# A change to a kernel

A Trainium2 kernel in raw Bass. Each change is traced through the code before it is run; then its result is given, and at the end why.

## The inputs

From the reference program:

~~~python
D_MODEL = 1024
BATCH = 1
SEQ = 1024
DEPTH = 1
CTX_LEN = 256
GRID_W = 64
DN_HEADS = 8
DN_HEAD_DIM = 128
DN_WIDTH = DN_HEADS * DN_HEAD_DIM
DN_CONV = 4
CHUNK = 64
LRU_WIDTH = 1024
LRU_BLOCKS = 16
LRU_BLOCK_DIM = LRU_WIDTH // LRU_BLOCKS
LRU_CONV = 4
LRU_C = 8.0
N_DIRS = 2
N_BRANCH = 2
D_FF = 4 * D_MODEL
FFN_CONV = 3
EPS = 1e-6
IN_SIZES = (DN_WIDTH, DN_WIDTH, DN_WIDTH, DN_WIDTH, N_DIRS * DN_HEADS, N_DIRS * DN_HEADS,
            LRU_WIDTH, LRU_WIDTH, N_BRANCH * D_MODEL)
D_IN = sum(IN_SIZES)
kernel_name = "hybrid_deltanet_rglru_convffn_dit"
~~~

The reference program's inputs, by name, type and shape:

~~~text
x: float32 [1, 1024, 1024]
c: float32 [1, 1024]
ctx: float32 [1, 256, 1024]
c_ctx: float32 [1024]
w_ada: float32 [1, 1024, 6144]
b_ada: float32 [1, 6144]
g_pre_mix: float32 [1, 1024]
g_post_mix: float32 [1, 1024]
g_pre_ffn: float32 [1, 1024]
g_post_ffn: float32 [1, 1024]
w_in: float32 [1, 1024, 8224]
b_merge: float32 [1, 2048]
dn_conv: float32 [1, 4, 3072]
dn_a_log: float32 [1, 2, 8]
dn_dt_bias: float32 [1, 2, 8]
dn_onorm: float32 [1, 128]
lru_conv: float32 [1, 4, 1024]
lru_conv_b: float32 [1, 1024]
lru_w_rg: float32 [1, 2, 16, 64, 64]
lru_b_rg: float32 [1, 2, 1024]
lru_w_ig: float32 [1, 2, 16, 64, 64]
lru_b_ig: float32 [1, 2, 1024]
lru_lambda: float32 [1, 2, 1024]
w_branch_dn: float32 [1, 1024, 1024]
w_branch_lru: float32 [1, 1024, 1024]
w_out: float32 [1, 1024, 1024]
w_up: float32 [1, 1024, 8192]
ffn_dw: float32 [1, 3, 3, 4096]
ffn_dw_b: float32 [1, 4096]
w_down: float32 [1, 4096, 1024]
~~~

## The kernel

This version passes the check below. Parts that the changes do not touch are left out, as marked.

~~~python
from contextlib import ExitStack
import concourse.bass as bass
from concourse import mybir
F32 = mybir.dt.float32
F32R = mybir.dt.float32r
BF16 = mybir.dt.bfloat16
ALU = mybir.AluOpType
ACT = mybir.ActivationFunctionType
AX_X = mybir.AxisListType.X
P = 128
D = 1024
KT = D // P
N_CTX = 256
SEQ = 1024
T = N_CTX + SEQ
# ... lines 16 to 22 left out
FF_TILES = D_FF // P
GRID_W = 64
ROWS = SEQ // GRID_W
# ... lines 26 to 28 left out
SEG_ALL = [(0, 256), (256, 512), (768, 512)]
SEG_LAT = [(256, 512), (768, 512)]
# ... lines 31 to 47 left out
def norm_and_modulate(nc, sh, io):
    with ExitStack() as ctx:
        sb = lambda n, s, d=F32: ctx.enter_context(nc.sbuf_tensor(n, s, d))
# ... lines 51 to 70 left out
        m_ok = sem("a_m_ready")
        vec_ok = sem("a_vectors_ready")
        sq_ok = sem("a_squares_ready")
# ... lines 74 to 100 left out
        def _(e):
# ... lines 102 to 104 left out
            with e.Fori(0, 2) as i:
                for s in range(2):
                    e.wait_ge(ada_used, i * 2 + s + 1)
                    e.dma_start(ada_w[:, s], ada[:, :, bass.ds(i * 1024 + s * 512, 512)]).then_inc(ada_in[s], 16)
        @block.scalar
        def _(e):
# ... lines 111 to 116 left out
            for t in range(NCH):
                if t:
                    e.wait_ge(sq_ok, t)
                e.activation(sq_junk[:], tok[:, t, :], ACT.Square, accum_out=ss[:, t:t + 1]).then_inc(sq_ok, 1)
            e.wait_ge(sq_ok, NCH)
            e.wait_ge(consts, 6)
            e.activation(rms[:], ss[:], ACT.Sqrt, bias=sh.eps[:, 0:1], scale=1.0 / D).then_inc(rms_ok, 1)
# ... lines 124 to 138 left out
        def _(e):
# ... lines 140 to 145 left out
            with e.Fori(0, 2) as i:
                for s in range(2):
                    e.wait_ge(ada_in[s], i * 16 + 16)
                    for b in range(4):
                        for k in range(KT):
                            mm = e.matmul(ps_m[:, bass.ds(i * 16 + s * 8 + b * 2, 2)], ada_w[:, s, k, b * P:b * P + P],
# ... lines 152 to 165 left out
        def _(e):
# ... lines 167 to 178 left out
            e.tensor_tensor(sh.m[:, 0:2 * KT], ps_m[:, 0:4 * KT].rearrange("p (n s) -> p n s", s=2),
                            sh.par[:, PB_ADA:PB_ADA + 2 * KT].unsqueeze(2).broadcast_to([P, 2 * KT, 2]), ALU.add).then_inc(m_ok, 1)
            e.wait_ge(m_ok, 1)
            m = sh.m
            for s in range(2):
                e.scalar_tensor_tensor(out=sh.pre_mix[:, s, :], in0=m[:, KT:2 * KT, s], scalar=1.0,
                                       in1=sh.par[:, P_PRE_MIX:P_PRE_MIX + KT], op0=ALU.add, op1=ALU.mult).then_inc(vec_ok, 1)
# ... lines 186 to 238 left out
def decay_gates(nc, sh, io):
    with ExitStack() as ctx:
        sb = lambda n, s, d=F32: ctx.enter_context(nc.sbuf_tensor(n, s, d))
# ... lines 242 to 251 left out
        up = sb("g_up", [32, T])
# ... lines 253 to 313 left out
        def _(e):
# ... lines 315 to 323 left out
            e.tensor_scalar(x[:], ab[:], dt_b[:, 0:1], None, ALU.add).then_inc(dve, 1)
            e.wait_ge(act, 2)
            e.tensor_scalar(up[:], em[:], 1.0, None, ALU.add).then_inc(dve, 1)
            e.wait_ge(dve, 5)
            e.reciprocal(rec[:], up[:]).then_inc(dve, 1)
            e.scalar_tensor_tensor(out=em[:], in0=up[:], scalar=-1.0, in1=em[:], op0=ALU.add, op1=ALU.subtract).then_inc(dve, 1)
# ... lines 330 to 333 left out
            e.tensor_tensor(ln[:], ln[:], em[:], ALU.add).then_inc(dve, 1)
            e.wait_ge(dve, 9)
            e.scalar_tensor_tensor(out=x[:], in0=x[:], scalar=0.0, in1=ln[:], op0=ALU.max, op1=ALU.add).then_inc(dve, 1)
# ... lines 337 to 361 left out
        def _(e):
# ... lines 363 to 367 left out
            e.activation(ln[:], up[:], ACT.Ln).then_inc(act, 1)
# ... lines 369 to 374 left out
            for d in range(2):
                e.activation(sh.eg_tot[:, :, d * 8:d * 8 + 8], ps_c[:, 160 + d * 80:240 + d * 80].rearrange("p (c h) -> p c h", c=NCH), ACT.Exp)
# ... lines 377 to 382 stand in the diff
def batch_chunks(ib):
    back = sorted(BWD_ORDER[2 * ib:2 * ib + 2])
    return [(0, 2 * ib), (0, 2 * ib + 1), (1, back[0]), (1, back[1])]
def deltanet(nc, sh, io):
    with ExitStack() as ctx:
        sb = lambda n, s, d=F32: ctx.enter_context(nc.sbuf_tensor(n, s, d))
        bank = lambda n: ctx.enter_context(nc.psum_tensor(n, [P, 512], F32))
        sem = sh.sem
        PADN = N_CTX + SEQ + 6
        CVN = PADN - 3
        LAT0 = N_CTX + 3
        LINE = ((0, 0, N_CTX), (LAT0, N_CTX, SEQ))
# ... lines 395 to 402 left out
        zs = sb("d_zs", [P, SEQ])
# ... lines 404 to 433 left out
        nsq, nln, nex, nrm = (sem(f"d_norm_{x}") for x in ("sq", "ln", "exp", "ok"))
# ... lines 435 to 441 left out
        osq, oln, oex, orow, y_ok, y_out = (sem(f"d_{x}") for x in ("osq", "oln", "oex", "orow", "y_ok", "y_out"))
# ... lines 443 to 448 left out
        FIRST_GROUPS = [(j, t0, tn) for j in range(3) for t0, tn in SEG_ALL]
        GROUPS = [(j, t0, tn) for j in range(4) for t0, tn in (SEG_LAT if j == 2 else SEG_ALL)]
        Z_ONLY = [(2, t0, tn) for t0, tn in SEG_LAT]
        N_FIRST, N_GROUPS = len(FIRST_GROUPS), len(GROUPS)
        def group_number(h, g):
            return g if h is None else h * N_GROUPS + (g + N_FIRST)
        K, V, Z, Q = range(4)
        def misc_number(h, name):
            first = ["kn0", "kn1", "kn2", "rows0"]
            turn = ["kr1", "kr2", "vr1", "vr2", "qn0", "qn1", "qn2", "kq1", "kq2", "kn0", "kn1", "kn2", "kq3", "kq4",
                    "rows0", "y0", "y1"]
            if h is None:
                return first.index(name)
# ... lines 462 to 471 stand in the diff
                wait(e, w_split[slot], job)
                e.dma_start(raw[:, slot], w_in[:, :, col]).then_inc(w_in_ok[slot], 16)
            def spread_g(hh, ib, n):
                wait(e, dd_ok, n)
                for d, c in (batch_chunks(ib)[0], batch_chunks(ib)[2]):
                    row = sh.grow_d[bass.ds(hh + d * HEADS, 1), c * P:c * P + 2 * P]
                    e.dma_start(rbt[:, 2 * d:2 * d + 2, :].rearrange("p c n -> p (c n)"), row.broadcast_to([P, 2 * P])).then_inc(rb_in, 16)
            def load_k(hh, part):
                lo, hi = ((0, N_CTX), (N_CTX, T))[part]
                src = sh.k_scratch[bass.ds(hh, 1), :, lo:hi].rearrange("o p n -> (o p) n")
                e.dma_start(kt[:, lo:hi], src).then_inc((kta_in, ktb_in)[part], 16)
            cols = lambda base, h, ahead: bass.ds(h * P + (base + ahead * P), P)
# ... lines 484 to 492 left out
            def turn(h, more):
                for b in range(5):
                    if b < 3:
                        spread_g(h, b + 2, h * 5 + b + 2)
                    elif more:
                        spread_g(h + 1, b - 3, h * 5 + b + 2)
                    if more and b < 4:
                        slot, job, col = ((1, h * 2 + 2, cols(COL_V, h, 1)), (0, h * 2 + 2, cols(COL_Z, h, 0)),
                                          (1, h * 2 + 3, cols(COL_Q, h, 1)), (0, h * 2 + 3, cols(COL_K, h, 2)))[b]
                        weights(slot, job, col)
                    elif b == 0:
                        weights(0, h * 2 + 2, cols(COL_Z, h, 0))
                    if more and b == 3:
                        e.wait_ge(k_out, h * 32 + 64)
                        e.wait_ge(ks_ps, h * NCH + 4)
                        load_k(h + 1, 0)
                    if more and b == 4:
                        e.wait_ge(ks_ps, h * NCH + NCH)
                        load_k(h + 1, 1)
            with e.Fori(0, LAST) as h:
                turn(h, True)
            turn(LAST, False)
        @block.gpsimd
        def _(e):
            e.memset(pad[:], 0.0).then_inc(pad0, 1)
            e.sem_inc(y_out, 16)
# ... lines 519 to 526 left out
            def square(conv_no, norm_no):
# ... lines 528 to 548 left out
            def key_decay(h, s):
# ... lines 550 to 552 left out
                for d, c in enumerate((FWD_ORDER[s], BWD_ORDER[s])):
                    k = e.tensor_tensor(kd[:, s % 2, d], krow[:, c], sh.k_decay[:, c, bass.ds(h + d * 8, 1)].broadcast_to([P, P]),
                                        ALU.mult)
                k.then_inc(kd_ok, 1)
            def batch(h, b, more):
                n = h * 5 + b + 1
                inv = more or b < 4
                for i in range(SUBSTEPS):
# ... lines 561 to 570 left out
                    if (b, i) == (0, 8):
                        e.wait_ge(y_out, h * 16 + 16)
                        square(h * 3 + 2, h * 2 + 1)
                    if more and (b, i) == (1, 14):
                        square(h * 3 + 3, h * 2 + 2)
# ... lines 576 to 589 left out
            square(0, 0)
# ... lines 591 to 594 left out
            with e.Fori(0, LAST) as h:
# ... lines 596 to 600 left out
        def _(e):
# ... lines 602 to 637 left out
            def add_identity_product(bank, sign, of, first=True):
                e.matmul(bank[:], sh.ident_r[:, sign], of[:].rearrange("p c n -> p (c n)"), start=first, stop=False)
# ... lines 640 to 663 left out
            def newton_r(n):
# ... lines 665 to 670 left out
                add_identity_product(ps_x, 1, tt, first=False)
# ... lines 672 to 797 left out
        def _(e):
            e.sem_inc(o_step, 32)
            def tap(conv_no, j, hh, t, evacuated, cv_free=None):
# ... lines 801 to 809 left out
                e.scalar_tensor_tensor(out=cv[:], in0=pad[:, t:t + CVN], scalar=w, in1=cv[:], op0=ALU.mult,
                                       op1=ALU.add).then_inc(conv_ok if t == W_CONV - 1 else conv_step, 1)
# ... lines 812 to 831 left out
            def first_u(n):
                e.wait_ge(am_ok, n * 7 + 1)
                wait(e, uf_ps, n)
                e.tensor_tensor(ut[:], am[:, 0].bitcast(F32), sh.ident[:].unsqueeze(1).broadcast_to([P, 4, P]),
                                ALU.add).then_inc(u1_ok, 1)
            def add_t(n, l):
                e.wait_ge(t_ps, n * 6 + l)
                e.tensor_tensor(tt[:], tt[:].bitcast(F32), of4(ps_t), ALU.add).then_inc(tt_ok, 1)
# ... lines 840 to 860 left out
            def outputs(h, s):
# ... lines 862 to 866 left out
                for d, c in enumerate((FWD_ORDER[s], BWD_ORDER[s])):
# ... lines 868 to 871 left out
                    else:
                        e.scalar_tensor_tensor(out=oc, in0=of4(ps_o)[:, d], scalar=g, in1=oc, op0=ALU.mult,
                                               op1=ALU.add).then_inc(o_step, 1)
                for d, c in enumerate((FWD_ORDER[s], BWD_ORDER[s])):
                    oc = o[:, c - CTX_CH]
                    e.wait_ge(o_step, o0 + 1 + d)
                    e.tensor_tensor(oc, oc, of4(ps_o)[:, d + 2], ALU.add).then_inc(o_step, 1)
# ... lines 879 to 921 left out
            def head_output(h):
# ... lines 923 to 927 left out
                e.tensor_reduce(oss[:], sqv, AX_X, ALU.add).then_inc(osq, 1)
# ... lines 929 to 955 left out
        def _(e):
            e.wait_ge(pad0, 1)
            def evacuate(h, g, groups, is_z, pad_free):
                _, t0, tn = groups[g]
                e.wait_ge(mm_ok, group_number(h, g) + 1)
                if is_z:
                    e.activation(zs[:, t0 - N_CTX:t0 - N_CTX + tn], ps_d[g % 2][:, 0:tn], ACT.Silu).then_inc(evac, 1)
                    return
                if pad_free is not None:
                    wait(e, conv_ok, pad_free)
                c0 = t0 + PAD_LEFT if t0 < N_CTX else t0 + PAD_LEFT + 3
                e.activation(pad[:, c0:c0 + tn], ps_d[g % 2][:, 0:tn], ACT.Copy).then_inc(evac, 1)
# ... lines 968 to 1065 left out
            def head_output(h):
# ... lines 1067 to 1071 left out
                e.dma_start(sh.y_dn[bass.ds(h, 1)].rearrange("o p n -> (o p) n"), nt[:, 0:SEQ]).then_inc(y_out, 16)
            for g in range(3):
                evacuate(None, g, FIRST_GROUPS, False, 0)
            silu(0, None)
            for g in range(3, 6):
                evacuate(None, g, FIRST_GROUPS, False, 1)
# ... lines 1078 to 1082 left out
            for g in range(6, 9):
                evacuate(None, g, FIRST_GROUPS, False, 2)
# ... lines 1085 to 1093 left out
            with e.Fori(0, LAST) as h:
# ... lines 1095 to 1100 left out
            e.wait_ge(y_out, 16 + 16 * HEADS)
def rg_lru(nc, sh, io):
    with ExitStack() as ctx:
        sb = lambda n, s, d=F32: ctx.enter_context(nc.sbuf_tensor(n, s, d))
        sem = sh.sem
        PADN = N_CTX + SEQ + 6
# ... lines 1107 to 1117 left out
        gy = sb("l_gy", [P, SEQ])
        gm = sb("l_gm", [P, 2, SEQ])
        y = sb("l_y", [P, SEQ])
# ... lines 1121 to 1131 left out
        a_ok, th_ok, a2_ok, m_ok, sq_ok, ix_ok, in_ok, h_ok, y_step, y_out, g_out = (
            sem(f"l_{x}") for x in ("a_ok", "tanh_ok", "a2_ok", "m_ok", "sqrt_ok", "ix_ok", "inp_ok", "h_ok", "y_step",
                                    "y_out", "g_done"))
# ... lines 1135 to 1138 left out
        JOBS, GROUPS, GATES = len(jobs), len(groups), 12
        w_in = weight_view(io["w_in"][0])
        @block.sync
        def _(e):
            e.wait_ge(zero, 2)
            with e.Fori(0, KT) as m:
                for j, (col, _) in enumerate(jobs):
                    e.wait_ge(w_split, m * JOBS + j + 1)
                    e.dma_start(raw[:, j % 2], w_in[:, :, bass.ds(m * P + col, P)]).then_inc(w_in_ok[j % 2], 16)
                    if j == 0:
                        e.wait_ge(gate_ps, m * GATES + GATES)
                        for g, name in enumerate(("lru_w_rg", "lru_w_ig")):
                            for b in range(2):
                                src = io[name][0][:, bass.ds(m * 2 + b, 1)].rearrange("d o i j -> (o i) d j")
                                e.dma_start(wg[64 * b:64 * b + 64, 2 * g:2 * g + 2, 64 * b:64 * b + 64], src).then_inc(wg_in, 16)
        @block.gpsimd
        def _(e):
# ... lines 1156 to 1158 left out
            def split(m, j):
                e.wait_ge(w_in_ok[j % 2], m * 32 + 16 * (j // 2) + 16)
                e.wait_ge(mm_ok, m * GROUPS + (7, 9, 12, 14)[j])
# ... lines 1162 to 1171 left out
            with e.Fori(0, KT) as m:
# ... lines 1173 to 1176 left out
        def _(e):
            def project(m, g):
# ... lines 1179 to 1181 left out
                e.wait_ge(evac, m * GROUPS + g + 7)
# ... lines 1183 to 1189 left out
            with e.Fori(0, KT) as m:
# ... lines 1191 to 1200 left out
                for g in range(7, GROUPS):
                    project(m, g)
                e.wait_ge(ada_in, m * 16 + 16)
                for b in range(4):
                    for k in range(KT):
                        mm = e.matmul(ps_m[:, bass.ds(m * 8 + b * 2, 2)], ada_w[:, k, b * P:b * P + P], sh.silu_c[:, k, :],
# ... lines 1207 to 1209 left out
        def _(e):
            e.sem_inc(mm_ok, GROUPS)
            e.sem_inc(evac, GROUPS)
# ... lines 1213 to 1217 left out
            e.tensor_scalar(lam[:, 2], lam[:, 1], 1.0, None, ALU.add).then_inc(lam_v, 1)
            e.wait_ge(lam_v, 2)
            e.reciprocal(lam[:, 4], lam[:, 2]).then_inc(lam_v, 1)
            e.scalar_tensor_tensor(out=lam[:, 1], in0=lam[:, 2], scalar=-1.0, in1=lam[:, 1], op0=ALU.add,
# ... lines 1222 to 1227 left out
            e.tensor_tensor(lam[:, 3], lam[:, 3], lam[:, 1], ALU.add).then_inc(lam_v, 1)
            e.wait_ge(lam_v, 6)
            e.scalar_tensor_tensor(out=lam[:, 0], in0=lam[:, 0], scalar=0.0, in1=lam[:, 3], op0=ALU.max,
                                   op1=ALU.add).then_inc(lam_v, 1)
# ... lines 1232 to 1234 left out
            def conv(m):
                e.wait_ge(evac, m * GROUPS + 3 + GROUPS)
                w = lambda t: sh.par[:, bass.ds(m + P_LRU_CONV + t * KT, 1)]
                b = sh.par[:, bass.ds(m + P_LRU_CONV_B, 1)]
                for i, (c0, t0, tn) in enumerate(((0, 0, N_CTX), (N_CTX + 3, N_CTX, SEQ))):
                    x = xc[:, t0:t0 + tn]
                    e.tensor_scalar(x, pad[:, c0:c0 + tn], w(0), b, ALU.mult, ALU.add).then_inc(conv_step, 1)
                    for t in range(1, W_CONV):
                        e.wait_ge(conv_step, m * 6 + 3 * i + t)
                        e.scalar_tensor_tensor(out=x, in0=pad[:, c0 + t:c0 + t + tn], scalar=w(t), in1=x, op0=ALU.mult,
                                               op1=ALU.add).then_inc(xc_ok if t == W_CONV - 1 else conv_step, 1)
            def scans(m):
                for d in range(2):
                    e.wait_ge(a2_ok, m * 2 + d + 1)
                    e.wait_ge(th_ok, m * 2 + d + 1)
                    e.scalar_tensor_tensor(out=q[:, d], in0=q[:, d], scalar=1.0, in1=r[:, d], op0=ALU.add,
                                           op1=ALU.mult).then_inc(m_ok, 1)
                for d in range(2):
                    e.wait_ge(sq_ok, m * 2 + d + 1)
# ... lines 1254 to 1256 left out
                    if d == 0:
                        e.tensor_tensor_scan(r[:, 0], a[:, 0], ig[:, 0], 0.0, ALU.mult, ALU.add).then_inc(h_ok, 1)
                    else:
                        back = lambda x, lo, hi: x[:, 1, hi - 1:(lo - 1 if lo else None):-1]
                        e.tensor_tensor_scan(back(r, 0, N_CTX), back(a, 0, N_CTX), back(ig, 0, N_CTX), 0.0, ALU.mult,
                                             ALU.add).then_inc(h_ok, 1)
                        e.wait_ge(h_ok, m * 3 + 2)
                        e.tensor_tensor_scan(back(r, N_CTX, T), back(a, N_CTX, T), back(ig, N_CTX, T), r[:, 1, 0:1],
                                             ALU.mult, ALU.add).then_inc(h_ok, 1)
                e.wait_ge(h_ok, m * 3 + 3)
                e.wait_ge(y_out, m * 16 + 16)
                e.tensor_tensor(y[:], r[:, 0, N_CTX:T], r[:, 1, N_CTX:T], ALU.add).then_inc(y_step, 1)
                e.wait_ge(y_step, m * 2 + 1)
                e.tensor_tensor(y[:], y[:], gy[:], ALU.mult).then_inc(y_step, 1)
            e.sem_inc(y_out, 16)
            with e.Fori(0, KT) as m:
# ... lines 1273 to 1275 left out
            e.tensor_tensor(sh.m[:, 2 * KT:], ps_m[:, 0:8 * KT].rearrange("p (n s) -> p n s", s=2),
                            sh.par[:, PB_ADA + 2 * KT:PB_ADA + 6 * KT].unsqueeze(2).broadcast_to([P, 4 * KT, 2]),
                            ALU.add).then_inc(m_done, 1)
# ... lines 1279 to 1281 left out
            e.scalar_tensor_tensor(out=sh.pre_ffn[:], in0=sh.m[:, 4 * KT:5 * KT, 0], scalar=1.0,
                                   in1=sh.par[:, P_PRE_FFN:P_PRE_FFN + KT], op0=ALU.add, op1=ALU.mult).then_inc(m_done, 1)
# ... lines 1284 to 1286 left out
        def _(e):
# ... lines 1288 to 1297 left out
            def evacuate(m, g):
                j, t0, tn = groups[g]
                e.wait_ge(mm_ok, m * GROUPS + g + 1 + GROUPS)
                src = ps_d[g % 3][:, 0:tn]
                if j == 0:
                    c0 = t0 + PAD_LEFT if t0 < N_CTX else t0 + PAD_LEFT + 3
                    e.activation(pad[:, c0:c0 + tn], src, ACT.Copy).then_inc(evac, 1)
                elif j == 1:
                    e.activation(gy[:, t0 - N_CTX:t0 - N_CTX + tn], src, ACT.Gelu_apprx_tanh).then_inc(evac, 1)
                else:
                    if t0 == N_CTX:
                        e.wait_ge(g_out[j - 2], m * 16 + 16)
                    e.activation(gm[:, j - 2, t0 - N_CTX:t0 - N_CTX + tn], src, ACT.Sigmoid,
                                 bias=cols[:, 2 + j:3 + j]).then_inc(evac, 1)
            e.sem_inc(ada_used, 1)
# ... lines 1313 to 1319 stand in the diff
                                (6, of_tile(rows, 64, 96))):
                    src = src[:, :, bass.ds(m, 1)]
                    e.activation(cols[:, c0:c0 + src.shape[1]].unsqueeze(2), src, ACT.Copy).then_inc(cols_ok, 1)
# ... lines 1323 to 1331 stand in the diff
                n = 0
                for g, dst in enumerate((r, r, ig, ig)):
                    d = g % 2
                    for t0, tn in SEG_ALL:
                        e.wait_ge(gate_ps, m * GATES + n + 1 + GATES)
                        e.activation(dst[:, d, t0:t0 + tn], ps_g[n % 4][:, 0:tn], ACT.Sigmoid,
                                     bias=cols[:, g:g + 1]).then_inc(gate_ok, 1)
                        n += 1
                for d in range(2):
# ... lines 1341 to 1355 stand in the diff
class WeightStream:
    def __init__(self, nc, sh, ctx, tag, slots):
        sb = lambda n, d: ctx.enter_context(nc.sbuf_tensor(f"{tag}_{n}", [P, slots, KT, P], d))
# ... lines 1359 to 1369 left out
def merge(nc, sh, io):
    with ExitStack() as ctx:
        sb = lambda n, s, d=F32: ctx.enter_context(nc.sbuf_tensor(n, s, d))
        sem = sh.sem
        w = WeightStream(nc, sh, ctx, "m", 2)
# ... lines 1375 to 1381 stand in the diff
        ps = [ctx.enter_context(nc.psum_tensor(f"m_ps{i}", [P, 512], F32)) for i in range(4)]
        ps_s = ctx.enter_context(nc.psum_tensor("m_ps_s", [P, 2, 512], F32))
# ... lines 1384 to 1386 left out
        tok_in, v_hi_ok, v_lo_ok, mm_ok, evac, part, gates_used = (
            sem(f"m_{x}") for x in ("tok_in", "v_hi_ok", "v_lo_ok", "mm_ok", "evac", "part", "gates_used"))
        sq_ok, sacc_ok, sum_ps, ln_ok, rs_ok, xt_ps, t_ok, h_ok, ut_ok = (
            sem(f"m_{x}") for x in ("sq_ok", "sacc_ok", "sum_ps", "ln_ok", "rs_ok", "xt_ps", "t_ok", "h_ok", "ut_ok"))
        block = ctx.enter_context(nc.Block())
        weights = [weight_view(io[n][0]) for n in ("w_branch_dn", "w_branch_lru", "w_out")]
        h2 = sh.h2
        @block.sync
        def _(e):
            for b in range(3):
                if b < 2:
                    for k in range(KT):
# ... lines 1399 to 1401 left out
                        e.dma_start(stage[:, k % 2], (sh.y_dn, sh.y_lru)[b][k]).then_inc(y_in[k % 2], 16)
                with e.Fori(0, KT // 2) as i:
                    for s in range(2):
                        e.wait_ge(w.split[s], i + b * KT // 2 + 1)
                        e.dma_start(w.raw[:, s], weights[b][:, :, bass.ds(i * 2 * P + s * P, P)]).then_inc(w.loaded[s], 16)
                        if b < 2:
                            e.wait_ge(gates_used, i * 2 + b * KT + s + 1)
                            e.dma_start(gate[:, s], sh.gates[bass.ds(i * 2 + b * KT + s, 1)].rearrange("o p n -> (o p) n")).then_inc(g_in[s], 16)
        @block.gpsimd
        def _(e):
# ... lines 1412 to 1416 left out
            for b in range(3):
                with e.Fori(0, KT // 2) as i:
# ... lines 1419 to 1424 stand in the diff
                with e.Fori(0, KT // 2) as i:
                    for s in range(2):
                        e.wait_ge(w.split[s], i + b * KT // 2 + 2)
                        for t in range(2):
# ... lines 1429 to 1431 left out
                            for k in range(KT):
                                if g == 0:
                                    e.wait_ge(v_lo_ok, b * KT + k + 1)
                                for wt, v in ((w.hi, sh.v_hi), (w.lo, sh.v_hi), (w.hi, sh.v_lo)):
                                    mm = e.matmul(ps[g][:], wt[:, s, k], v[:, k, t * 512:t * 512 + 512],
                                                  start=(n == 0), stop=(n == 3 * KT - 1))
# ... lines 1438 to 1444 stand in the diff
                    mm = e.matmul(ps_s[:, t], sh.ones[:], sacc[:, t * 512:t * 512 + 512], start=True, stop=True)
                mm.then_inc(sum_ps, 1)
# ... lines 1447 to 1457 left out
        def _(e):
# ... lines 1459 to 1462 left out
            for b in range(2):
                for k in range(KT):
                    split_lo(b * KT + k, stage[:, k % 2])
                with e.Fori(0, KT // 2) as i:
                    for s in range(2):
                        e.wait_ge(g_in[s], i * 16 + b * 64 + 16)
                        for t in range(2):
                            g = 2 * s + t
                            e.wait_ge(mm_ok, i * 4 + b * 16 + g + 1 + 4)
                            dst = h2[:, bass.ds(i * 2 + s, 1), t * 512:t * 512 + 512].rearrange("p o n -> p (o n)")
# ... lines 1473 to 1475 left out
                            else:
                                e.tensor_tensor(tmp[:, t], ps[g][:], gt, ALU.mult).then_inc(evac, 1)
                                e.wait_ge(evac, i * 4 + 16 + g + 1 + 4)
                                e.tensor_tensor(dst, dst, tmp[:, t], ALU.add).then_inc(part, 1)
                        if b == 0:
                            e.wait_ge(evac, i * 4 + 2 * s + 2 + 4)
                        else:
                            e.wait_ge(part, i * 4 + 2 * s + 2)
                        e.sem_inc(gates_used, 1)
            for k in range(KT):
                split_lo(2 * KT + k, h2[:, k])
            for k in range(KT):
# ... lines 1488 to 1496 stand in the diff
                                       op0=ALU.mult, op1=ALU.mult).then_inc(t_ok, 1)
                e.wait_ge(t_ok, k + 1)
# ... lines 1499 to 1511 stand in the diff
                if k >= 2:
                    e.wait_ge(v_lo_ok, 3 * KT + k - 1)
                e.scalar_tensor_tensor(out=stage[:, k % 2], in0=h2[:, k], scalar=sh.pre_ffn[:, k:k + 1], in1=rs[:],
# ... lines 1515 to 1519 left out
        def _(e):
# ... lines 1521 to 1527 left out
            e.wait_ge(part, 16)
            e.wait_ge(mm_ok, 36)
            for k in range(KT):
                e.activation(sh.v_hi[:, k], h2[:, k], ACT.Copy).then_inc(v_hi_ok, 1)
            for i in range(KT):
                for t in range(2):
                    g = 2 * (i % 2) + t
                    e.wait_ge(mm_ok, 36 + 2 * i + t + 1)
                    if t == 0:
# ... lines 1537 to 1545 stand in the diff
                    e.wait_ge(h_ok, 2 * KT)
                    e.wait_ge(t_ok, KT)
                e.activation(rs[:], ps_s[:].rearrange("p t n -> p (t n)"), ACT.Ln, bias=sh.eps[:, 0:1], scale=1.0 / D).then_inc(ln_ok, 1)
                e.wait_ge(ln_ok, r + 1)
                e.activation(rs[:], rs[:], ACT.Exp, scale=-0.5).then_inc(rs_ok, 1)
# ... lines 1551 to 1558 stand in the diff
                e.wait_ge(ut_ok, k + 1)
                e.activation(sh.v_hi[:, k], stage[:, k % 2], ACT.Copy).then_inc(v_hi_ok, 1)
def conv_ffn(nc, sh, io, out):
    with ExitStack() as ctx:
        sb = lambda n, s, d=F32: ctx.enter_context(nc.sbuf_tensor(n, s, d))
# ... lines 1564 to 1566 left out
        cacc = sb("f_cacc", [P, ROWS, GRID_W])
        ge = sb("f_ge", [P, SEQ])
        f = sb("f_f", [P, SEQ])
        f_hi = sb("f_hi", [P, 2, SEQ], F32R)
        f_lo = sb("f_lo", [P, 2, SEQ], F32R)
        acc = sb("f_acc", [P, KT, SEQ])
        rs = img[:].rearrange("p a b -> p (a b)")[:, 0:SEQ]
# ... lines 1574 to 1576 left out
        zero, gate_ps, gate_ok, val_ps, tap, ge_ok, f_ok, fh_ok, fl_ok, down_ps, down_ok = (
            sem(f"f_{x}") for x in ("zero", "gate_ps", "gate_ok", "val_ps", "tap", "ge_ok", "f_ok", "fh_ok", "fl_ok",
                                    "down_ps", "down_ok"))
        sq_ok, sacc_ok, sum_ps, ln_ok, rs_ok, t_ok, o_ok, ot_ps, ot_ok = (
            sem(f"f_{x}") for x in ("sq_ok", "sacc_ok", "sum_ps", "ln_ok", "rs_ok", "t_ok", "o_ok", "ot_ps", "ot_ok"))
        stored = [sem(f"f_stored{i}") for i in range(2)]
        block = ctx.enter_context(nc.Block())
        TURNS = FF_TILES // 2
        w_up = weight_view(io["w_up"][0])
        w_down = io["w_down"][0]
        def jobs(g, up, down):
            todo = [("gate", 0, 0, g * 2)] * up
            todo += [("down", 0, 1, g * 2 - 1), ("down", 1, 2, g * 2 - 1)] * down
            todo += [("val", 0, 0, g * 2 + 1), ("gate", 1, 1, g * 2), ("val", 1, 2, g * 2)] * up
            return todo
        def acc_rows(t):
            return (ge, f)[t % 2][:]
        def slot_free(e, g, kind, i):
            first = isinstance(g, int) and g == 0
            if kind == "gate" and i == 0 and not first:
# ... lines 1597 to 1599 left out
            elif kind == "down":
                e.wait_ge((gate_ps, val_ps)[i], g * 4)
            elif i == 1 and not first:
                e.wait_ge(down_ps, g * 16)
        def turns(e, body):
            body(0, 1, 0)
            with e.Fori(1, TURNS) as g:
                body(g, 1, 1)
            body(TURNS, 0, 1)
        @block.sync
        def _(e):
            def body(g, up, down):
                for kind, i, slot, earlier in jobs(g, up, down):
                    if not (isinstance(earlier, int) and earlier == 0):
                        e.wait_ge(w.split[slot], earlier)
                    if kind == "down":
                        rows = w_down[bass.ds(g * 2 * P + (i - 2) * P, P)]
                        e.dma_start(w.raw[:, slot].rearrange("p k n -> p (k n)"), rows).then_inc(w.loaded[slot], 16)
                    else:
                        c0 = i * P + (D_FF if kind == "val" else 0)
                        e.dma_start(w.raw[:, slot], w_up[:, :, bass.ds(g * 2 * P + c0, P)]).then_inc(w.loaded[slot], 16)
# ... lines 1621 to 1627 left out
        def _(e):
# ... lines 1629 to 1632 left out
            def body(g, up, down):
                for kind, i, slot, earlier in jobs(g, up, down):
                    if kind == "down" and i == 0:
# ... lines 1636 to 1642 left out
        def _(e):
            e.sem_inc(gate_ok, 2)
            e.sem_inc(f_ok, 2)
            e.sem_inc(down_ok, 4)
# ... lines 1647 to 1660 left out
            def down_jobs(g):
# ... lines 1662 to 1664 left out
                for n in range(KT):
                    for t in range(2):
                        grp = 2 * n + t
                        e.wait_ge(down_ok, g * 16 + grp - 16 + 1)
                        m = 0
                        for i, s in ((0, 1), (1, 2)):
                            for wt, v in ((w.hi, f_hi), (w.lo, f_hi), (w.hi, f_lo)):
                                mm = e.matmul(ps_d[grp % 4][:], wt[:, s, n], v[:, i, t * 512:t * 512 + 512],
# ... lines 1673 to 1675 left out
            def body(g, up, down):
                for kind, i, slot, earlier in jobs(g, up, down):
                    if kind != "down":
# ... lines 1679 to 1682 left out
            e.wait_ge(sacc_ok, KT)
            for t in range(2):
                mm = e.matmul(ps_g[t][:], sh.ones[:], cacc[:].rearrange("p a b -> p (a b)")[:, t * 512:t * 512 + 512], start=True, stop=True)
            mm.then_inc(sum_ps, 1)
            e.wait_ge(o_ok, KT)
            for t in range(KT):
                for half in range(2):
# ... lines 1690 to 1692 left out
                    for j in range(4):
                        tr = e.transpose(ps_d[n % 4][:, j * P:j * P + P], acc[:, 4 * half + j, t * P:t * P + P], sh.ident[:])
                    tr.then_inc(ot_ps, 1)
        @block.vector
        def _(e):
            def conv_tap(g, i, t):
                if t == 0:
                    e.wait_ge(gate_ok, g * 4 + 2 * i + 2 + 2)
                    e.wait_ge(ge_ok, g * 2 + i + 1)
                else:
                    e.wait_ge(tap, g * 18 + i * 9 + t)
                src = img[:, t // 3:t // 3 + ROWS, t % 3:t % 3 + GRID_W]
                wt = sh.par[:, bass.ds(g * 2 + P_FFN_DW + t * FF_TILES + i, 1)]
                if t == 0:
                    e.tensor_scalar(cacc[:], src, wt, sh.par[:, bass.ds(g * 2 + P_FFN_DW_B + i, 1)], ALU.mult, ALU.add).then_inc(tap, 1)
                else:
                    e.scalar_tensor_tensor(out=cacc[:], in0=src, scalar=wt, in1=cacc[:], op0=ALU.mult, op1=ALU.add).then_inc(tap, 1)
            def down_part(g, grp):
                n, t = grp // 2, grp % 2
                e.wait_ge(down_ps, g * 16 + grp - 16 + 1)
                dst = acc[:, n, t * 512:t * 512 + 512]
                e.tensor_tensor(dst, dst, ps_d[grp % 4][:], ALU.add).then_inc(down_ok, 1)
            def product(g, i):
                e.wait_ge(ge_ok, g * 2 + i + 2)
                for t in range(2):
                    e.wait_ge(val_ps, g * 4 + 2 * i + t + 1)
# ... lines 1719 to 1731 stand in the diff
                    product(g, 1)
            e.memset(acc[:], 0.0).then_inc(zero, 1)
# ... lines 1734 to 1746 stand in the diff
                                       op0=ALU.mult, op1=ALU.mult).then_inc(t_ok, 1)
                e.wait_ge(t_ok, k + 1)
                e.tensor_tensor(acc[:, k], acc[:, k], sh.h2[:, k], ALU.add).then_inc(o_ok, 1)
        @block.scalar
        def _(e):
# ... lines 1752 to 1758 left out
            def gelu(g, i):
                e.wait_ge(tap, g * 18 + 9 * i + 9)
                e.activation(ge[:], cacc[:].rearrange("p a b -> p (a b)"), ACT.Gelu_apprx_tanh).then_inc(ge_ok, 1)
# ... lines 1762 to 1766 left out
            def body(g, up, down):
                if up:
# ... lines 1769 to 1771 left out
                    gate_out(g, 1)
                    gelu(g, 1)
# ... lines 1774 to 1783 stand in the diff
            e.wait_ge(ln_ok, 2)
            e.activation(rs[:], rs[:], ACT.Exp, scale=-0.5).then_inc(rs_ok, 1)
# ... lines 1786 to 1791 left out
def build(nc, io, out):
    sh = Shared()
    with ExitStack() as ctx:
        sb = lambda n, s, d=F32: ctx.enter_context(nc.sbuf_tensor(n, s, d))
        sh.held = []
# ... lines 1797 to 1799 left out
        sh.sem = take
        sh.par = sb("par", [P, N_PAR])
        sh.m = sb("m_ada", [P, 48, 2])
        sh.pre_mix = sb("v_pre_mix", [P, 2, KT])
        sh.post_mix = sb("v_post_mix", [P, KT])
        sh.pre_ffn = sb("v_pre_ffn", [P, KT])
        sh.post_ffn = sb("v_post_ffn", [P, KT])
        sh.silu_c = sb("silu_c", [P, KT, 2])
        sh.ident = sb("ident", [P, P])
        sh.ones = sb("ones", [P, P])
        sh.warm = sb("warm", [P, 2])
        sh.eps = sb("eps", [P, 2])
        sh.grow_d = nc.dram_tensor("decay_scratch", (16, T), F32).ap()
        sh.k_scratch = nc.dram_tensor("k_scratch", (HEADS, P, T), F32).ap()
        sh.y_dn = nc.dram_tensor("y_dn_scratch", (HEADS, P, SEQ), F32).ap()
        sh.y_lru = nc.dram_tensor("y_lru_scratch", (KT, P, SEQ), F32).ap()
        sh.gates = nc.dram_tensor("gate_scratch", (2 * KT, P, SEQ), F32).ap()
# ... lines 1817 to 1840 left out
        sh.h2 = sb("h2", [P, KT, SEQ])
        sh.v_hi = sb("v_hi", [P, KT, SEQ], F32R)
        sh.v_lo = sb("v_lo", [P, KT, SEQ], F32R)
# ... lines 1844 to 1869 left out
~~~

## The check

Each version is built for the chip and then run in the instruction-level simulator with its race detector on. The run must end, and the outputs must be finite and agree with the reference within bounds. A version can fail by a data race, a semaphore race, a deadlock, NaN or inf, wrong values, a read of memory that it has not written, or a refusal by the build. The simulator fills memory that was never written with NaN and refuses most reads of bytes that still belong to an earlier tile.

## Change 1, to the kernel above

~~~diff
--- before.py
+++ after.py
@@ -377,6 +377,7 @@
             e.activation(sh.k_decay[:], diff[:], ACT.Exp).then_inc(act, 1)
 SUBSTEPS = 18
 PIECES = 88
+SHARES = [15, 15, 10] + [15, 6] * 6 + [15, 10, 10]
 FWD_ORDER = list(range(NCH))
 BWD_ORDER = [1, 0] + list(range(NCH - 1, CTX_CH - 1, -1))
 RING = [0, 1, 0, 1, 2]
@@ -462,10 +463,17 @@
             if isinstance(h, int) and h == LAST:
                 turn = [x for x in turn if x[:2] not in ("kn", "ro")]
             return h * 17 + (4 + turn.index(name))
-        def pieces(g_sub):
-            return range(PIECES * g_sub // (5 * SUBSTEPS), PIECES * (g_sub + 1) // (5 * SUBSTEPS))
+        def first_piece(sub):
+            part = (sub // SUBSTEPS * sum(SHARES) + sum(SHARES[:sub % SUBSTEPS])) / (5 * sum(SHARES))
+            columns = [GROUPS[p // KT][2] for p in range(PIECES)]
+            return sum(sum(columns[:p + 1]) <= part * sum(columns) + 1 for p in range(PIECES))
+        PLACES = [first_piece(sub) for sub in range(5 * SUBSTEPS + 1)]
+        def pieces(sub):
+            return range(PLACES[sub], PLACES[sub + 1])
         def groups_done(b, i):
-            return [p // KT for p in pieces(b * SUBSTEPS + i) if p % KT == KT - 1]
+            place = lambda g: next(x for x in range(5 * SUBSTEPS) if PLACES[x + 1] >= (g + 1) * KT)
+            behind = {0: 8, 3: SUBSTEPS + 13}
+            return [g for g in range(N_GROUPS) if max(place(g), behind.get(g, 0)) == b * SUBSTEPS + i]
         @block.sync
         def _(e):
             def weights(slot, job, col):
@@ -1313,7 +1321,10 @@
             ada = weight_view(io["w_ada"][0])
             of_tile = lambda x, lo, hi: x[:, lo:hi].rearrange("p (g m) -> p g m", m=KT)
             rows = lam[:].rearrange("p r n -> p (r n)")
-            with e.Fori(0, KT) as m:
+            def store_y(m):
+                e.wait_ge(y_step, m * 2 + 2)
+                e.dma_start(sh.y_lru[bass.ds(m, 1)].rearrange("o p n -> (o p) n"), y[:]).then_inc(y_out, 16)
+            def turn(m, first):
                 e.wait_ge(ada_used, m + 1)
                 e.dma_start(ada_w[:], ada[:, :, bass.ds(m * 512 + 2 * D, 512)]).then_inc(ada_in, 16)
                 for c0, src in ((0, of_tile(sh.par, P_B_RG, P_B_RG + 32)), (4, of_tile(sh.par, P_B_MERGE, P_B_MERGE + 16)),
@@ -1323,9 +1334,9 @@
                 e.wait_ge(cols_ok, m * 3 + 3)
                 for g in range(3):
                     evacuate(m, g)
-                for g in range(3, 5):
-                    evacuate(m, g)
-                for g in range(5, 7):
+                if not first:
+                    store_y(m - 1)
+                for g in range(3, 7):
                     evacuate(m, g)
                 e.wait_ge(evac, m * GROUPS + 7 + GROUPS)
                 e.dma_start(sh.gates[bass.ds(m, 1)].rearrange("o p n -> (o p) n"), gm[:, 0]).then_inc(g_out[0], 16)
@@ -1341,15 +1352,17 @@
                     e.wait_ge(gate_ok, m * GATES + GATES + 12)
                     e.activation(a[:, d], r[:, d], ACT.Exp, scale=cols[:, 8 + d:9 + d]).then_inc(a_ok, 1)
                     e.activation(r[:, d], r[:, d], ACT.Tanh, scale=cols[:, 6 + d:7 + d]).then_inc(th_ok, 1)
-                for d in range(2):
-                    e.wait_ge(m_ok, m * 2 + d + 1)
-                    e.activation(q[:, d], q[:, d], ACT.Sqrt).then_inc(sq_ok, 1)
                 for g in range(7, GROUPS):
                     evacuate(m, g)
                 e.wait_ge(evac, m * GROUPS + GROUPS + GROUPS)
                 e.dma_start(sh.gates[bass.ds(m + KT, 1)].rearrange("o p n -> (o p) n"), gm[:, 1]).then_inc(g_out[1], 16)
-                e.wait_ge(y_step, m * 2 + 2)
-                e.dma_start(sh.y_lru[bass.ds(m, 1)].rearrange("o p n -> (o p) n"), y[:]).then_inc(y_out, 16)
+                for d in range(2):
+                    e.wait_ge(m_ok, m * 2 + d + 1)
+                    e.activation(q[:, d], q[:, d], ACT.Sqrt).then_inc(sq_ok, 1)
+            turn(0, True)
+            with e.Fori(1, KT) as m:
+                turn(m, False)
+            store_y(KT - 1)
             e.wait_ge(y_out, 16 + 16 * KT)
             for i in range(2):
                 e.wait_ge(g_out[i], 16 + 16 * KT)
@@ -1375,7 +1388,7 @@
         stage = sb("m_stage", [P, 2, SEQ])
         gate = sb("m_gate", [P, 2, SEQ])
         tmp = sb("m_tmp", [P, 2, 512])
-        sq = sb("m_sq", [P, SEQ])
+        sq = sb("m_sq", [P, 2, SEQ])
         sacc = sb("m_sacc", [P, SEQ])
         rs = sb("m_rs", [P, SEQ])
         tok = sb("m_tok", [P, KT, D])
@@ -1419,6 +1432,12 @@
                     for s in range(2):
                         e.wait_ge(mm_ok, i * 4 + b * 16 + 2 * s + 2)
                         w.split_job(e, sh.ones[:], s, i + b * KT // 2)
+            e.wait_ge(sum_ps, 1)
+            for k in range(1, KT):
+                e.wait_ge(sq_ok, KT + k + 1)
+                if k > 1:
+                    e.wait_ge(sacc_ok, KT + k - 1)
+                e.tensor_tensor(sacc[:], sq[:, 0] if k == 1 else sacc[:], sq[:, k % 2], ALU.add).then_inc(sacc_ok, 1)
         @block.tensor
         def _(e):
             for b in range(3):
@@ -1438,7 +1457,7 @@
                                     n += 1
                             mm.then_inc(mm_ok, 1)
             for r in range(2):
-                e.wait_ge(sacc_ok, (r + 1) * KT)
+                e.wait_ge(sacc_ok, (KT, 2 * KT - 1)[r])
                 if r:
                     e.wait_ge(ln_ok, 1)
                 for t in range(2):
@@ -1488,9 +1507,9 @@
                 e.wait_ge(sq_ok, k + 1)
                 if k:
                     e.wait_ge(sacc_ok, k)
-                    e.tensor_tensor(sacc[:], sacc[:], sq[:], ALU.add).then_inc(sacc_ok, 1)
+                    e.tensor_tensor(sacc[:], sacc[:], sq[:, k % 2], ALU.add).then_inc(sacc_ok, 1)
                 else:
-                    e.tensor_copy(sacc[:], sq[:]).then_inc(sacc_ok, 1)
+                    e.tensor_copy(sacc[:], sq[:, 0]).then_inc(sacc_ok, 1)
             e.wait_ge(rs_ok, 1)
             for k in range(KT):
                 e.scalar_tensor_tensor(out=h2[:, k], in0=h2[:, k], scalar=sh.post_mix[:, k:k + 1], in1=rs[:],
@@ -1499,13 +1518,6 @@
                 for t in range(2):
                     e.wait_ge(xt_ps, 2 * k + t + 1)
                     e.tensor_tensor(h2[:, k, t * 512:t * 512 + 512], h2[:, k, t * 512:t * 512 + 512], ps_t[t][:], ALU.add).then_inc(h_ok, 1)
-                e.wait_ge(sq_ok, KT + k + 1)
-                if k:
-                    e.wait_ge(sacc_ok, KT + k)
-                    e.tensor_tensor(sacc[:], sacc[:], sq[:], ALU.add).then_inc(sacc_ok, 1)
-                else:
-                    e.wait_ge(sum_ps, 1)
-                    e.tensor_copy(sacc[:], sq[:]).then_inc(sacc_ok, 1)
             e.wait_ge(rs_ok, 2)
             for k in range(KT):
                 e.wait_ge(h_ok, 2 * KT)
@@ -1537,9 +1549,9 @@
                         e.wait_ge(v_lo_ok, 2 * KT + i + 1)
                     e.activation(h2[:, i, t * 512:t * 512 + 512], ps[g][:], ACT.Copy).then_inc(evac, 1)
                 e.wait_ge(evac, 32 + 2 * i + 2 + 4)
-                if i:
-                    e.wait_ge(sacc_ok, i)
-                e.activation(sq[:], h2[:, i], ACT.Square).then_inc(sq_ok, 1)
+                if i >= 2:
+                    e.wait_ge(sacc_ok, i - 1)
+                e.activation(sq[:, i % 2], h2[:, i], ACT.Square).then_inc(sq_ok, 1)
             for r in range(2):
                 e.wait_ge(sum_ps, r + 1)
                 if r:
@@ -1551,8 +1563,8 @@
                 if r == 0:
                     for k in range(KT):
                         e.wait_ge(h_ok, 2 * k + 2)
-                        e.wait_ge(sacc_ok, KT + k)
-                        e.activation(sq[:], h2[:, k], ACT.Square).then_inc(sq_ok, 1)
+                        e.wait_ge(sacc_ok, KT + (max(k - 2, 1) if k >= 2 else 0))
+                        e.activation(sq[:, k % 2], h2[:, k], ACT.Square).then_inc(sq_ok, 1)
             for k in range(KT):
                 e.wait_ge(t_ok, KT + k + 1)
                 e.activation(stage[:, k % 2], stage[:, k % 2], ACT.Identity, bias=sh.m[:, 3 * KT + k, 0:1]).then_inc(ut_ok, 1)
@@ -1719,13 +1731,25 @@
                     if t == 0:
                         e.wait_ge(fl_ok, g * 2 + i + 1)
                     e.tensor_tensor(f[:, t * 512:t * 512 + 512], ge[:, t * 512:t * 512 + 512], ps_v[t][:], ALU.mult).then_inc(f_ok, 1)
+            def square_sum(k):
+                e.wait_ge(sq_ok, k + 1)
+                sums, square = cacc[:].rearrange("p a b -> p (a b)"), (ge, f)[k % 2][:]
+                if k == 0:
+                    e.tensor_copy(sums, square).then_inc(sacc_ok, 1)
+                else:
+                    e.wait_ge(sacc_ok, k)
+                    e.tensor_tensor(sums, sums, square, ALU.add).then_inc(sacc_ok, 1)
             def body(g, up, down):
-                for grp in range(16):
-                    if down:
-                        down_part(g, grp)
-                    if up and grp < 9:
-                        conv_tap(g, 0, grp)
+                taps_ahead = 7 if down else 0
+                for grp in range(16 * down):
+                    down_part(g, grp)
+                    if up and grp % 2 and grp // 2 < taps_ahead:
+                        conv_tap(g, 0, grp // 2)
+                    if not up and grp % 2 and grp > 1:
+                        square_sum(grp // 2 - 1)
                 if up:
+                    for t in range(taps_ahead, 9):
+                        conv_tap(g, 0, t)
                     product(g, 0)
                     for t in range(9):
                         conv_tap(g, 1, t)
@@ -1734,13 +1758,7 @@
             e.wait_ge(zero, 2)
             e.sem_inc(ge_ok, 1)
             turns(e, body)
-            for k in range(KT):
-                e.wait_ge(sq_ok, k + 1)
-                if k == 0:
-                    e.tensor_copy(cacc[:].rearrange("p a b -> p (a b)"), ge[:]).then_inc(sacc_ok, 1)
-                else:
-                    e.wait_ge(sacc_ok, k)
-                    e.tensor_tensor(cacc[:].rearrange("p a b -> p (a b)"), cacc[:].rearrange("p a b -> p (a b)"), ge[:], ALU.add).then_inc(sacc_ok, 1)
+            square_sum(KT - 1)
             e.wait_ge(rs_ok, 1)
             for k in range(KT):
                 e.scalar_tensor_tensor(out=acc[:, k], in0=acc[:, k], scalar=sh.post_ffn[:, k:k + 1], in1=rs[:],
@@ -1774,10 +1792,10 @@
                     f_high(g, 1)
             turns(e, body)
             for k in range(KT):
-                e.wait_ge(down_ok, 4 + 16 * TURNS)
-                if k:
-                    e.wait_ge(sacc_ok, k)
-                e.activation(ge[:], acc[:, k], ACT.Square).then_inc(sq_ok, 1)
+                e.wait_ge(down_ok, 4 + 16 * (TURNS - 1) + 2 * k + 2)
+                if k >= 2:
+                    e.wait_ge(sacc_ok, k - 1)
+                e.activation((ge, f)[k % 2][:], acc[:, k], ACT.Square).then_inc(sq_ok, 1)
             e.wait_ge(sum_ps, 1)
             for t in range(2):
                 e.activation(rs[:, t * 512:t * 512 + 512], ps_g[t][:], ACT.Ln, bias=sh.eps[:, 0:1], scale=1.0 / D).then_inc(ln_ok, 1)
~~~

### Trace

1. Hunks in order.
- Deltanet: `SHARES`, `first_piece` and `PLACES` are added, and `pieces` and `groups_done` are rewritten. Touched: which projection pieces fall in which of the 90 substeps, banks `ps_d[g % 2]`, `pad`, `zs`, `mm_ok`, `evac`.
- rg_lru scalar: `store_y` and `turn(m, first)`. The y store moves into the next turn before groups 3 to 6, turn 0 is peeled, and the Sqrt moves behind groups 7 and 8.
- merge: `sq` gets two slots. The second-round square sum moves from vector to gpsimd with seven adds. The tensor wait becomes `(KT, 2 * KT - 1)[r]`, and the waits on `sacc_ok` are renumbered.
- conv_ffn vector: down parts and taps interleave differently, and `square_sum` runs inside the last turn. The scalar squares go to `ge` and `f` by turns, with earlier `down_ok` waits.

2. Piece table. `SHARES` has 3 + 12 + 3 = 18 entries and sums to 40 + 126 + 35 = 201. Group widths are 256, 512, 512 for K, V and Q and 512, 512 for Z; times 8 pieces this is 38912 columns. At sub 0 the part is 0, so `256 <= 1` is false and the place is 0. At sub 90 the part is 1005/1005, so the place is 88. The table is monotone and every piece falls in exactly one substep.

3. Group ends, at 38.72 columns per share. Group 0 (2048) needs 52.9 shares: sub 3, held to 8. Group 1 (6144): 158.7, sub 13. Group 2: 264.5, sub 23. Group 3: 317.4, sub 27, held to 31. Then group 4 is 37, 5 is 47, 6 is 56, 7 is 65, 8 is 70, 9 is 79, 10 is 89. The old table gave 8, 16, 24, 32, 40, 49, 57, 65, 73, 81, 89. The order of groups stays ascending, and each g appears once.

4. Can the held evacuations block the tensor queue on `ps_d[g % 2]`? Group 2 needs the bank of group 0. After sub 13 the sum is 160 shares, 6195 columns, short of 6144 + 512, so its first piece is in sub 14, after the evacuation in sub 8. Group 5 starts after group 4 ends in sub 37, and group 3 leaves in 31. No cycle comes from the hold.

5. Can an earlier evacuation wait for a tap that comes later? Group 3 moves from 32 to 31 and waits for the K convolution through `wait(e, conv_ok, pad_free)`. The gpsimd `square(h * 3 + 3, ...)` stands at `(1, 14)`, sub 32, so the K taps are due about then, and the hold at `SUBSTEPS + 13` aims right at them. Group 8 moves from 73 to 70, while V is complete in `pad` at 47, so its taps have about 23 substeps. The substeps of the taps, the silu and the weight splits are left out. That no queue waits on itself there is not shown; no printed line contradicts it.

6. Is a weight slot read before its split? The first V piece falls in sub 23 (10725 columns reached, 10496 needed), two substeps earlier than before, and the next K piece in sub 0. Sync issues V at b == 0 and K at b == 3, well ahead. The gpsimd positions and the tensor's waits are left out, so this remains the main open place. A hazard here would likely be a cycle.

7. rg_lru, trips 0, 1 and 7. Turn 0 stores no `y`. Turn 1 evacuates groups 0 to 2, then `store_y(0)` waits `y_step` 2. Turn 7 stores 6, and the tail stores 7 with y_step 16. Vector in `scans(1)` waits `y_out` 32: the preset 16 plus the store of turn 0, which scalar issues before group 3 of turn 1. The final wait 16 + 16*8 = 144 is met.

8. Which protections went away with the old y_step wait at a turn's end? `gy` is written by groups 3 and 4, still after `store_y(m - 1)`; so are `r`, `a` and the `ig` sigmoids. Only `pad` and `cols` are written earlier. `pad` is read by `conv(m - 1)`; scalar waited in turn m-1 for `gate_ps`, matmuls that consume the convolved `xc`. `cols` is read by scalar's own activations: the wait on `evac` covers the gm bias, and `m_ok`, reached through `a2_ok` and `th_ok`, covers Exp and Tanh. Both are ordered.

9. Sqrt after groups 7 and 8: could those groups depend on `sq_ok`? Project waits on `evac`, and split waits on `mm_ok` m*GROUPS + 14. Vector waits on `sq_ok` in `scans`, which is followed by nothing that feeds groups 7 and 8 of the same turn. The gpsimd loop body is partly left out; the printed waits make no cycle.

10. merge round one. Square i uses slot i % 2 and from i = 2 waits `sacc_ok` i - 1; the sum of i - 2 leaves exactly i - 1. Square 7 waits 6, which sum 5 gives. Correct.

11. merge round two. Squares 0 and 1 wait 8, the whole first round. Gpsimd k = 1 waits `sq_ok` 10 and adds both slots, leaving 9. Square 2 (slot 0) and square 3 (slot 1) wait 8 + 1, both slots last read by that add. Square 4 waits 10, given by add 2; square 7 waits 13, given by add 5. Seven adds leave 15, which is the tensor's `2 * KT - 1`.

12. Two engines now increment `sacc_ok`. Is that a semaphore race? Gpsimd starts after `wait_ge(sum_ps, 1)`, and that matmul waited for 8, so all vector increments come first. The same wait frees `sacc` from the round-one matmuls; `sum_ps` sits on the last one, and the Trainium skill's TensorE page says matmuls complete in program order. Gpsimd operands are SBUF float32, each core on its own partitions, with `sacc_ok` waits between adds. `rs` is still overwritten only after `t_ok` KT.

13. Space in merge: h2, v_hi and v_lo are 96 KiB; stage, gate, tmp, sq, sacc, rs and tok are 68; three 8 KiB weight buffers make 24. That is 188 KiB plus a few KiB of vectors and tables, against about 208 usable as the SBUF page gives it.

14. conv_ffn turns. Turn 0: `range(0)`, then nine taps. Middle turns: taps 0 to 6 follow groups 1, 3, ..., 13, then taps 7 and 8, so the `tap` numbering is unchanged. The first tap waits for `gate_ok`, whose gate 0 job precedes the down job on tensor. No cycle.

15. Last turn: after groups 3, 5, ..., 15 come sums 0 to 6, and sum 7 follows `turns`. Square k waits 4 + 16*(TURNS-1) + 2k + 2; for k = 0 groups 0 and 1 are done, and vector stands behind group 3. For k = 6 groups 12 and 13 are done before 15. `acc[:, k]` is final after t = 0 and 1.

16. Are `ge`, `f` and `cacc` free? Vector finished reading `ge` in the last product, before the down parts. `f` feeds `f_hi` and `f_lo`, which every down group's matmuls consume before `down_ok` moves. `cacc` was read by the gelu whose `ge_ok` the product waited for. From k = 2 the wait `sacc_ok` k - 1 frees each slot.

17. Weighing: every printed count closes. The riskiest new access is gpsimd's write to `sacc`, closed by `e.wait_ge(sum_ps, 1)`. The residual doubt is a deadlock in the deltanet substeps that are left out (steps 5 and 6). The forecast is a pass.

Verdict before the run: it passes the check (chance of passing: 77 in 100).

### Result

The version passed the check.

## Why change 1 passed

A near version failed with a data race:

~~~text
RaceCondition: Single-core race (core 0)
WRITE(l_gy) without proper synchronization with prior op READ(l_gy) which is DVE instruction #1527, but this WRITE is only synchronized with DVE instructions through #1520.
Prior Instruction I-7176 : DVE TensorTensor wait:S[l_y_step]>=R[DVE_tmp_7136] out=[dt.float32@l_y_set:[[1024, 128], [1, 1024]]] in=[dt.float32@l_y_set:[[1024, 128], [1, 1024]], dt.float32@l_gy_set:[[1024, 128], [1, 1024]]] op=AluOpType.mult  update:S[l_y_step]++1
[cut]
~~~

From that version to this one:

~~~diff
--- before.py
+++ after.py
@@ -378,4 +378,5 @@
 SUBSTEPS = 18
 PIECES = 88
+SHARES = [15, 15, 10] + [15, 6] * 6 + [15, 10, 10]
 FWD_ORDER = list(range(NCH))
 BWD_ORDER = [1, 0] + list(range(NCH - 1, CTX_CH - 1, -1))
@@ -463,8 +464,15 @@
                 turn = [x for x in turn if x[:2] not in ("kn", "ro")]
             return h * 17 + (4 + turn.index(name))
-        def pieces(g_sub):
-            return range(PIECES * g_sub // (5 * SUBSTEPS), PIECES * (g_sub + 1) // (5 * SUBSTEPS))
+        def first_piece(sub):
+            part = (sub // SUBSTEPS * sum(SHARES) + sum(SHARES[:sub % SUBSTEPS])) / (5 * sum(SHARES))
+            columns = [GROUPS[p // KT][2] for p in range(PIECES)]
+            return sum(sum(columns[:p + 1]) <= part * sum(columns) + 1 for p in range(PIECES))
+        PLACES = [first_piece(sub) for sub in range(5 * SUBSTEPS + 1)]
+        def pieces(sub):
+            return range(PLACES[sub], PLACES[sub + 1])
         def groups_done(b, i):
-            return [p // KT for p in pieces(b * SUBSTEPS + i) if p % KT == KT - 1]
+            place = lambda g: next(x for x in range(5 * SUBSTEPS) if PLACES[x + 1] >= (g + 1) * KT)
+            behind = {0: 8, 3: SUBSTEPS + 13}
+            return [g for g in range(N_GROUPS) if max(place(g), behind.get(g, 0)) == b * SUBSTEPS + i]
         @block.sync
         def _(e):
@@ -1327,12 +1335,10 @@
                 for g in range(3):
                     evacuate(m, g)
-                for g in range(3, 5):
-                    evacuate(m, g)
-                for g in range(5, 7):
+                if not first:
+                    store_y(m - 1)
+                for g in range(3, 7):
                     evacuate(m, g)
                 e.wait_ge(evac, m * GROUPS + 7 + GROUPS)
                 e.dma_start(sh.gates[bass.ds(m, 1)].rearrange("o p n -> (o p) n"), gm[:, 0]).then_inc(g_out[0], 16)
-                if not first:
-                    store_y(m - 1)
                 n = 0
                 for g, dst in enumerate((r, r, ig, ig)):
~~~

The easiest place to break was the deferred y store. The old turn ended with `e.wait_ge(y_step, m * 2 + 2)`, which stood before every later write of `gy` by scalar. Vector reads `gy` in `e.tensor_tensor(y[:], y[:], gy[:], ALU.mult).then_inc(y_step, 1)`.

Now turn m runs groups 0 to 2, then `store_y(m - 1)`, whose wait is y_step 2m, and only then `for g in range(3, 7)`. Groups 3 and 4 are the `j == 1` writes of `gy`, so the product of turn m-1, the one read of `gy` in that turn, is finished.

The near version called `store_y(m - 1)` after the `gm[:, 0]` store, behind groups 3 to 6. Its message names the pair: WRITE(l_gy) against the READ by DVE instruction #1527, I-7176, a mult that updates `l_y_step`, while the write was ordered only through #1520. The deciding rule comes from the message and the Trainium skill's overview: engines run independently and only semaphores order them. The `evac`, `gate_ps` and `m_ok` waits precede the product and cannot stand in for `y_step`.

The near version also lacked the `SHARES` schedule; its message does not touch that. That the unordered write would corrupt data on a chip is possible, not run.

The trace in hindsight. Step 8 decided it: `gy` is written by groups 3 and 4, "still after `store_y(m - 1)`", which is exactly the order the near version lacked.

Step 8 is false in "Only `pad` and `cols` are written earlier": `ada_w` is also written before `store_y`, by the `dma_start` at the head of `turn`, guarded by `e.wait_ge(ada_used, m + 1)`.

Step 4 is false in "so its first piece is in sub 14": after sub 14 the sum is 166 shares, 6427 columns, still short of 6656, so the first piece of group 2 is in sub 15 (181 shares, 7008 columns). That is also after the evacuation in sub 8, so the conclusion stands.

The group ends of step 3, the `sacc_ok` values (8, then 15) and the last-turn sums hold when recounted.

Steps 5 and 6 left the deltanet queues open; the pass settles that the simulator met no deadlock or race there. Step 5's timing of the taps, step 8's link from `gate_ps` to `pad`, step 9's vector and gpsimd loops and step 13's three weight buffers rested on left-out lines.

To carry over. When a store and its semaphore wait are deferred into the next loop trip, list every buffer whose last read that wait also covered, and check that the wait still precedes each one's next write or that another wait covers it.
